# A change to a kernel

A Trainium2 kernel in Tile. Each change is traced through the code before it is run; then its result is given, and at the end why.

## The inputs

From the reference program:

~~~python
D_MODEL = 1024
BATCH = 1
SEQ = 512
DEPTH = 1
HEAD_DIM = 64
MOBA_HEADS = 8
NSA_HEADS = 8
NSA_GROUPS = 2
NSA_HPG = NSA_HEADS // NSA_GROUPS
N_HEADS_TOTAL = MOBA_HEADS + NSA_HEADS
MOBA_WIDTH = MOBA_HEADS * HEAD_DIM
NSA_WIDTH = NSA_HEADS * HEAD_DIM
NSA_KV_WIDTH = NSA_GROUPS * HEAD_DIM
MOBA_BLOCK = 256
MOBA_TOPK = 3
CMP_LEN = 32
CMP_STRIDE = 16
CMP_HIDDEN = 256
SEL_BLOCK = 64
SEL_TOPN = 16
WINDOW = 512
NUM_BUCKETS = 32
MAX_DISTANCE = 1024
Q_CHUNK = 64
EPS = 1e-6
NEG = -1e30
BIG = 1e30
SPLIT_SIZES = (MOBA_WIDTH, MOBA_WIDTH, MOBA_WIDTH, MOBA_WIDTH, NSA_WIDTH, NSA_KV_WIDTH, NSA_KV_WIDTH, NSA_KV_WIDTH, NSA_KV_WIDTH, NSA_KV_WIDTH, NSA_KV_WIDTH, 3 * NSA_HEADS, NSA_WIDTH, 2 * D_MODEL)
IN_WIDTH = sum(SPLIT_SIZES)
kernel_name = 'hybrid_moba_nsa_gated_block'
_drawn_inputs = setup_inputs
def setup_inputs(seed: int = 0) -> dict:
    key = jax.random.key(seed)
    ks = jax.random.split(key, 19)
    def normal(k, shape, s):
        return jax.random.normal(k, shape, jnp.float32) * s
    def gain(k, shape):
        return 1.0 + 0.1 * jax.random.normal(k, shape, jnp.float32)
    L = DEPTH
    flat = CMP_LEN * HEAD_DIM
    return {
        'x': normal(ks[0], (BATCH, SEQ, D_MODEL), 1.0),
        'norm_w': gain(ks[1], (L, D_MODEL)),
        'w_in': normal(ks[2], (L, D_MODEL, IN_WIDTH), D_MODEL ** -0.5),
        'q_norm_a': gain(ks[3], (L, HEAD_DIM)),
        'k_norm_a': gain(ks[4], (L, HEAD_DIM)),
        'q_norm_b': gain(ks[5], (L, HEAD_DIM)),
        'k_norm_cmp': gain(ks[6], (L, HEAD_DIM)),
        'k_norm_sel': gain(ks[7], (L, HEAD_DIM)),
        'k_norm_win': gain(ks[8], (L, HEAD_DIM)),
        'cmp_pos_k': normal(ks[9], (L, CMP_LEN, HEAD_DIM), 0.1),
        'cmp_w1_k': normal(ks[10], (L, flat, CMP_HIDDEN), flat ** -0.5),
        'cmp_w2_k': normal(ks[11], (L, CMP_HIDDEN, HEAD_DIM), CMP_HIDDEN ** -0.5),
        'cmp_pos_v': normal(ks[12], (L, CMP_LEN, HEAD_DIM), 0.1),
        'cmp_w1_v': normal(ks[13], (L, flat, CMP_HIDDEN), flat ** -0.5),
        'cmp_w2_v': normal(ks[14], (L, CMP_HIDDEN, HEAD_DIM), CMP_HIDDEN ** -0.5),
        'rel_bias': normal(ks[15], (NUM_BUCKETS, N_HEADS_TOTAL), 0.5),
        'w_branch_a': normal(ks[16], (L, MOBA_WIDTH, D_MODEL), MOBA_WIDTH ** -0.5),
        'w_branch_b': normal(ks[17], (L, NSA_WIDTH, D_MODEL), NSA_WIDTH ** -0.5),
        'w_out': normal(ks[18], (L, D_MODEL, D_MODEL), D_MODEL ** -0.5),
    }
def setup_inputs(seed=0):
    import zlib
    import numpy as np
    out = dict(_drawn_inputs(seed))
    spreads = {}
    factors = {'norm_w': 3.103,
     'q_norm_a': 8.0,
     'k_norm_a': 8.0,
     'q_norm_b': 8.0,
     'k_norm_cmp': 8.0,
     'k_norm_sel': 8.0,
     'k_norm_win': 8.0,
     'cmp_pos_k': 8.0,
     'cmp_pos_v': 7.002}
    for name, (base, spread) in spreads.items():
        noise = np.random.default_rng([zlib.crc32(name.encode()), seed]).standard_normal(out[name].shape)
        drawn = base * np.exp(spread * noise) if base else spread * noise
        out[name] = jnp.asarray(drawn.astype(out[name].dtype))
    for name, factor in factors.items():
        out[name] = (out[name] * factor).astype(out[name].dtype)
    return out
~~~

## The kernel

This version passes the check below. Parts that the changes do not touch are left out, as marked.

~~~python
import heapq
import itertools
from collections import deque
from contextlib import ExitStack
import numpy as np
import concourse.bass as bass
import concourse.tile as tile
from concourse import mybir
from concourse._compat import with_exitstack
F32 = mybir.dt.float32
F32R = mybir.dt.float32r
AF = mybir.ActivationFunctionType
ALU = mybir.AluOpType
AX = mybir.AxisListType
S = 512
D = 1024
DH = 64
P = 128
NT = S // P
KT = D // P
NEG = -1e30
EPS = 1e-6
TW = 640
NG = 16
C32 = 32
CMPH = 256
COFF, NCST = {}, 0
for _n, _w in (("ident", P), ("ii", DH), ("cmask", NT * C32), ("rowv", NT), ("hmask", 2), ("pos", 32), ("w2", 256)):
    COFF[_n] = (NCST, _w)
    NCST += _w
POFF = [0, 128, 384, 768]
WT = 560
NATT = 39
NW = 8
NRAW = 6
WGATES = False
WOUT = True
SCRATCH = 2048
NWARM = 44
LAT = 60
SHARE_A = 1.0
SHARE_F = 1.1
SHARE_C = 1.0
LAG = 20000
XR = 6000.0
MARGIN = 300
XQ = 1200
QA, KA_, VA, ZA, QB, KC, VC, KSL, VSL, KWN, VWN, GB, ZB, GM = (
    0, 512, 1024, 1536, 2048, 2560, 2688, 2816, 2944, 3072, 3200, 3328, 3352, 3864)
def tok_pieces():
    r = lambda a, n: list(range(a, a + n))
    d = {f"qk{p}": r(QA + 128 * p, 128) + r(KA_ + 128 * p, 128) for p in range(4)}
    d.update({f"v{i}": r(VA + 256 * i, 256) for i in range(2)})
    d.update({f"qb{i}": r(QB + 256 * i, 256) for i in range(2)})
    d["kb"] = r(KSL, 128) + r(KWN, 128) + r(GB, 24)
    d["vb"] = r(VSL, 128) + r(VWN, 128)
    return d
def chan_pieces():
    out = {"kc": KC, "vc": VC}
    for j in range(4):
        out[f"za{j}"] = ZA + 128 * j
        out[f"zb{j}"] = ZB + 128 * j
    for j in range(16):
        out[f"gm{j}"] = GM + 128 * j
    return out
def tok_layout():
    lay, n = {}, 0
    for name, cols in tok_pieces().items():
        lay[name] = (n, KT // 2, len(cols))
        n += KT // 2
    return lay, n
@with_exitstack
def hybrid_kernel(ctx: ExitStack, tc: tile.TileContext, x, x0, xT, wtok, wchan, gains, w1,
                  relone, wbr, wout, consts, out):
    nc = tc.nc
    cp = ctx.enter_context(tc.tile_pool(name="cp", bufs=1))
    wp = ctx.enter_context(tc.tile_pool(name="wp", bufs=NW))
    pg = ctx.enter_context(tc.tile_pool(name="pg", bufs=2, space=bass.MemoryType.PSUM))
    pss = ctx.enter_context(tc.tile_pool(name="pss", bufs=2, space=bass.MemoryType.PSUM))
    pst = ctx.enter_context(tc.tile_pool(name="pst", bufs=3, space=bass.MemoryType.PSUM))
    pso = ctx.enter_context(tc.tile_pool(name="pso", bufs=1, space=bass.MemoryType.PSUM))
    drp = ctx.enter_context(tc.tile_pool(name="drp", bufs=1, space=bass.MemoryType.DRAM))
    ET = mybir.EngineType
    ctx.enter_context(tc.manual_schedule(engines={ET.PE, ET.DVE, ET.Activation, ET.Pool, ET.SP}))
    uid = [0]
    def nm(s):
        uid[0] += 1
        return f"{s}{uid[0]}"
    now = [0.0]
    heap, seq = [], itertools.count()
    free = {"A": 1900.0, "D": 0.0, "P": 800.0, "Q": 400.0}
    OUT = {"A": 105, "D": 85, "P": 30}
    done, marked = {}, {}
    ap_ = ctx.enter_context(tc.tile_pool(name="att", bufs=NATT))
    sp = ctx.enter_context(tc.tile_pool(name="sp", bufs=2))
    RES = {"g": (pg, 2), "s": (pss, 2), "t": (pst, 3), "o": (pso, 1), "sb": (sp, 3), "gmt": (sp, 3), "nraw": (sp, 4),
           "ph": (sp, 3), "P": (sp, 2), "p0": (sp, 2), "T": (sp, 2), "pf": (sp, 2)}
    held = {k: [] for k in RES}
    waiters = {k: [] for k in RES}
    owner, keep = {}, []
    ENG = {"A": nc.scalar, "D": nc.vector, "d": nc.vector, "P": nc.gpsimd, "p": nc.gpsimd}
    lock = {"d": 0.0, "P": 0.0}
    def ca(n):
        return 93 + 0.834 * n
    def cap(n):
        return 51 + 0.834 * n
    def cd(n):
        return 65 + 1.045 * n
    def cg(n):
        return 180 + 2.08 * n
    def cm(n):
        return 4.5 + 0.4427 * n
    def either(n):
        return {"d": cd(n), "P": cg(n)}
    def ends(k, t, n):
        t = max(t, free[k.upper()])
        if k in lock:
            o = lock["d" if k == "P" else "P"]
            return max(t + n, o + n - 55 if o > t else 0.0)
        return (max(t, lock["d"]) if k == "p" else t) + n
    class Chain:
        def __init__(c, t=None, held=False):
            c.t = now[0] if t is None else t
            c.q = deque()
            c.held = held
        def start(c, t):
            c.t, c.held = t, False
            if c.q:
                c.push()
        def push(c):
            heapq.heappush(heap, (c.t, next(seq), c))
        def do(c, cost, fn, frees=None, slot=None):
            c.q.append((cost, fn, frees, slot))
            if len(c.q) == 1 and not c.held:
                c.push()
            return c
        def mark(c, *names):
            def f():
                for n in names:
                    done[n] = c.t
                    for fn in marked.pop(n, ()):
                        fn()
            return c.do(None, f)
        @staticmethod
        def after_mark(name, fn):
            if name in done:
                fn()
            else:
                marked.setdefault(name, []).append(fn)
        def call(c, fn):
            return c.do(None, fn)
        def step(c):
            cost, fn, frees, slot = c.q[0]
            if slot:
                t = room(slot)()
                if t is None:
                    waiters[slot].append(c)
                    return
                if t > c.t:
# ... lines 160 to 164 left out
            else:
                end, k = min((ends(k, c.t, n), k) for k, n in cost.items())
                if k in lock:
                    lock[k] = end
# ... lines 169 to 176 left out
        def ready(c):
            return None if c.q or c.held else c.t
    def dma(dst, src, n, t=None):
        nc.sync.dma_start(out=dst, in_=src)
        free["Q"] = max(free["Q"], (now[0] if t is None else t) + 1000) + max(450, n * P / 360)
        return free["Q"] + 1000
    def run_until(t):
        now[0] = max(now[0], t)
        while heap and heap[0][0] <= now[0]:
            heapq.heappop(heap)[2].step()
    def alloc(tag, name, shape=(P, 512), dt=F32):
        pool, n = RES[tag]
        t = pool.tile(list(shape), dt, name=nm(name), tag=tag, bufs=n)
        keep.append(t)
        h = held[tag]
        if len(h) >= n:
            h.remove(min((z for z in h if z[0] is not None), key=lambda z: z[0]))
        owner[id(t)] = o = [None, tag]
        h.append(o)
        return t
    def psum(tag, name, dt=F32):
        return alloc(tag, name, dt=dt)
    def release(t, when=None):
        o = owner[id(t)]
        o[0] = now[0] if when is None else when
        for c in waiters[o[1]]:
            c.t = max(c.t, o[0])
            c.push()
        waiters[o[1]].clear()
    def room(*tags):
        def f():
            r = 0.0
            for tag in tags:
                if len(held[tag]) >= RES[tag][1]:
                    t = [z[0] for z in held[tag] if z[0] is not None]
                    if not t:
                        return None
                    r = max(r, min(t))
            return r
        return f
    def need(*names):
        def f():
            t = [done.get(n) for n in names]
            return None if None in t else max(t)
        return f
    def all_of(*chains):
        def f():
            t = [c.ready() for c in chains]
            return None if None in t else max(t)
        return f
    class Group:
        def __init__(g, raws, outs):
            g.raws, g.outs = raws, outs
            g.uses = {}
            for o in outs:
                for z in (o,) if isinstance(o, int) else o[1:3]:
                    g.uses[z] = g.uses.get(z, 0) + 1
    class Stream:
        def __init__(w, entries, bufs, hi, lo):
            w.bufs, w.mk_hi, w.mk_lo = bufs, hi, lo
            w.raws, w.outs = [], []
            for e in entries:
# ... lines 239 to 242 left out
                else:
                    w.raws.append(e)
                    w.outs.append((None, 0, r0, o0))
            w.raw, w.out, w.chain, w.i, w.loaded, w.freed = {}, {}, {}, 0, 0, 0
            w.left, w.sums = {}, {}
        def load(w):
            i = w.loaded
            if i < len(w.raws) and i - w.freed < w.bufs:
                src, n = w.raws[i]
                t = wp.tile([P, WT], F32, name=nm("wr"), tag="wraw", bufs=NRAW)[:, :n]
                w.raw[i] = t, dma(t, src, 4 * n)
                w.loaded += 1
        def used(w, r, when=None):
            if r in w.sums:
                w.sums[r][2] -= 1
                if not w.sums[r][2]:
                    release(w.sums[r][0], when)
                return
            w.left[r] -= 1
            if not w.left[r]:
                w.freed += 1
                while w.loaded < len(w.raws) and w.loaded - w.freed < w.bufs:
                    w.load()
        def halves(w, c, i, n, raw, src):
            hi, lo = w.mk_hi()[:, :n], w.mk_lo()[:, :n]
            w.out[i] = hi, lo
            def f(e):
                if e is nc.scalar:
                    e.copy(hi, raw())
                else:
                    e.tensor_scalar(hi, raw(), 1.0, 1.0, op0=ALU.mult, op1=ALU.mult)
            c.do({"A": ca(n), "P": 78 + n}, f).mark((w, 0, i))
            c.do(either(n), lambda e: e.tensor_sub(lo, raw(), hi.bitcast(F32))).mark((w, 1, i))
            c.call(lambda: w.used(src, c.t))
        def split(w, upto):
            while len(w.chain) < min(upto, len(w.outs)):
                i = len(w.chain)
                g, k, r0, o0 = w.outs[i]
                o = 0 if g is None else g.outs[k]
                n = w.raws[r0][1]
                rs = [r0 + z for z in ((o,) if isinstance(o, int) else o[1:3]) if isinstance(z, int)]
                while w.loaded <= max(rs, default=-1):
                    assert w.loaded - w.freed < NRAW
                    w.load()
                for r in rs:
                    z = r - r0
                    w.left.setdefault(r, 1 if g is None else g.uses[z])
                if isinstance(o, int):
                    c = w.chain[i] = Chain(max(now[0], w.raw[r0 + o][1]))
                    w.halves(c, i, n, lambda t=w.raw[r0 + o][0]: t, r0 + o)
                    continue
                op, xa, xb, me, tag = o
                key = (o0, me)
                st = w.sums[key] = [None, [], g.uses.get(me, 0) + 1, None]
                c = w.chain[i] = Chain(held=True)
                ready = [max(now[0], *(w.raw[r][1] for r in rs))]
                wait = [w.sums[o0, z] for z in (xa, xb) if not isinstance(z, int)]
                get = lambda z, r0=r0, o0=o0: (w.raw[r0 + z][0] if isinstance(z, int) else w.sums[o0, z][0])
                idx = lambda z, r0=r0, o0=o0: r0 + z if isinstance(z, int) else (o0, z)
                def go(c=c, ready=ready, wait=wait):
                    if all(z[3] is not None for z in wait):
                        c.start(max(now[0], *ready, *(z[3] for z in wait)))
                def f(e, st=st, op=op, a=get(xa) if isinstance(xa, int) else xa, b=get(xb) if isinstance(xb, int) else xb,
                      get=get, tag=tag, n=n):
                    a, b = (z if not isinstance(z, str) else get(z) for z in (a, b))
                    st[0] = alloc(tag, "ws")
                    (e.tensor_add if op == "+" else e.tensor_sub)(st[0][:, :n], a, b)
                def after(c=c, st=st, xa=xa, xb=xb, idx=idx):
                    st[3] = c.t
                    for z in (xa, xb):
                        w.used(idx(z), c.t)
                    for fn in st[1]:
                        fn()
# ... lines 316 to 318 left out
                for z in pend:
                    z[1].append(go)
                if not pend:
                    go()
        def take(w, n, width):
            w.split(w.i + n)
            r = []
            for i in range(w.i, w.i + n):
                hi, lo = w.out.pop(i)
                r += [(hi[:, k:k + width], lo[:, k:k + width], w.chain[i])
                      for k in range(0, hi.shape[-1], width)]
            w.i += n
            return r
    def mm3(dst, sts, mvs, rows=1, start=True, stop=True, again=False):
        n = len(sts)
        cost = cm(dst.shape[-1]) * rows
        for k in range(0, n, rows):
            ks = range(k, k + rows)
            cs = {id(z[2]): z[2] for i in ks for z in (sts[i], mvs[i]) if z[2]}.values()
            if cs:
                yield all_of(*cs)
# ... lines 340 to 345 left out
    hh = cp.tile([P, KT, S], F32R, name="hh")
    hl = cp.tile([P, KT, S], F32R, name="hl")
    warm = cp.tile([P, 2], mybir.dt.bfloat16, name="warm")
    nc.gpsimd.memset(warm, 0.0)
    wcol = cp.tile([P, KT], F32, name="wcol")
    mhalf = cp.tile([P, 8], F32, name="mhalf")
    nc.gpsimd.memset(mhalf, -0.5)
    ones = cp.tile([P, 1], F32, name="ones")
    nc.gpsimd.memset(ones, 1.0)
    cst = cp.tile([P, NCST], F32, name="cst")
    gn = cp.tile([P, 6, DH], F32, name="gn")
    identr = cp.tile([P, P], F32R, name="identr")
    onesr = cp.tile([P, P], F32R, name="onesr")
    nc.vector.tensor_copy(onesr, ones.to_broadcast([P, P]))
    rx = cp.tile([P, NT], F32, name="rx")
    nrx = cp.tile([P, NT], F32, name="nrx")
    R = cp.tile([P, S], F32, name="R")
    nc.scalar.activation(R[:, :8], mhalf, AF.Exp)
    kcs = cp.tile([P, 2, 2, C32], F32R, name="kcs")
    gate = cp.tile([P, 24, NT], F32, name="gate")
    def cview(name):
        o, n = COFF[name]
        return cst[:, o:o + n]
# ... lines 369 to 375 left out
    def rsqrt_mean(c, dst, ss, n, w, parts=P):
        v = (lambda z: z() if callable(z) else z)
        c.do({"D": 70}, lambda e: e.tensor_scalar(v(ss), v(ss), 1.0 / n, EPS, op0=ALU.mult, op1=ALU.add))
        c.do({"p": 430 + 150 * w}, lambda e: e.tensor_tensor(v(dst), v(ss), mhalf[:parts, :w], op=ALU.pow))
    def att(name, dt=F32R):
        return ap_.tile([P, 512], dt, name=nm(name), tag="a")
# ... lines 382 to 385 left out
    def load_x(k):
        xat[k] = dma(xts[k], xT[(k - 1) * P:k * P, :], 2048)
    now[0] = 700.0
    xat[0] = dma(first[:, :S + KT], x0, 2080)
    pw = pg.tile([P, 512], F32, name="pw", tag="g")
    for _ in range(NWARM):
        nc.tensor.matmul(pw[:, :P], warm[:, :1].to_broadcast([P, P]), warm[:, :1].to_broadcast([P, P]), start=True,
                         stop=True)
    def x_split(k):
        w = w8[:, k:k + 1]
        c = Chain(xat[k])
        c.do({"A": 613}, lambda e: e.activation(hh[:, k, :], xts[k], AF.Copy, scale=w)).mark(f"xh{k}")
        c.do({"d": 666}, lambda e: e.scalar_tensor_tensor(hl[:, k, :], xts[k], w, hh[:, k, :].bitcast(F32),
                                                          op0=ALU.mult, op1=ALU.subtract),
             first if k == KT - 1 else None).mark(f"xl{k}")
    sq_sum = att("sq", F32)
    sums = Chain(0.0)
    def x_square(k):
        c, b = Chain(xat[k] + XQ), {}
        def f(e):
            b["t"] = alloc("gmt", "xsq") if k else sq_sum
            e.activation(b["t"], xts[k], AF.Square)
        def add():
            sums.do(None, lambda t=c.t: setattr(sums, "t", max(sums.t, t)))
            if k:
                sums.do(either(512), lambda e: e.tensor_add(sq_sum, sq_sum, b["t"]), lambda: b["t"])
            if k == KT - 1:
                sums.mark("sq")
        c.do({"A": ca(512)}, f, None, "gmt" if k else None).call(add)
    rx_todo = []
    def with_rx(fn):
        if "rx" in done:
            fn()
        else:
            rx_todo.append(fn)
    def x_rms():
        yield need("sq")
        yield room("o")
        ps = psum("o", "pss")
        for t in range(NT):
            nc.tensor.matmul(ps[:, t:t + 1], sq_sum[:, t * P:(t + 1) * P], ones, start=True, stop=True)
        yield 856
        c = Chain(now[0] + 230)
        c.do({"D": 70}, lambda e: e.tensor_scalar(rx, ps[:, :NT], 1.0 / D, EPS, op0=ALU.mult, op1=ALU.add), ps)
        c.do({"p": 1030}, lambda e: e.tensor_tensor(rx, rx, mhalf[:, :NT], op=ALU.pow))
        c.mark("rx").call(lambda: [fn() for fn in rx_todo])
        x_diag(c)
    def x_diag(c):
        c.call(lambda: setattr(c, "t", max(c.t, done["ident"])))
        c.do({"p": 160}, lambda e: e.tensor_scalar(nrx, rx, -1.0, 1.0, op0=ALU.mult, op1=ALU.mult))
        rh, rl = (cp.tile([P, NT], dt_, name=n_) for n_, dt_ in (("rxh", F32R), ("rxl", F32)))
# ... lines 437 to 446 left out
    def x_rows():
        yield need("dg")
        yield room("t")
        ps = psum("t", "prx")
        for i in range(2):
            nc.tensor.matmul(ps, onesr, dg[i], start=(i == 0), stop=(i == 1))
        yield cm(S) * 2
        Chain(now[0] + 230).do({"A": 478}, lambda e: e.copy(R, ps), ps).mark("R")
    tlay, _ = tok_layout()
    cnames = list(chan_pieces())
    def tok_tiles(name):
        i0, nt, n = tlay[name]
        return [(wtok[i0 + i][:, :2 * n], 2 * n) for i in range(nt)]
    def chan_tiles(name):
        return [(wchan[cnames.index(name), i], 512) for i in range(2)]
    ORDER_T = ("v0", "qk0", "qk1", "kc", "qk2", "vc", "v1", "qk3", "qb0", "kb", "vb", "za0", "za1", "qb1", "za2", "za3", "zb0", "zb1", "zb2", "zb3")
    tiles = []
# ... lines 464 to 491 left out
    W = Stream(tiles, NRAW - 1, lambda: wp.tile([P, WT], F32R, name=nm("wh"), tag="whi"),
               lambda: wp.tile([P, WT], F32R, name=nm("wl"), tag="wlo"))
    W1 = Stream([(w1[kv, q], 512) for kv in range(2) for q in range(8)], 1, lambda: att("vh"), lambda: att("vl"))
    def ahead(f):
        W.split(W.i + min(4, int(f * 4 + 0.8)))
# ... lines 497 to 526 left out
    def gemm_chan(name, emit):
        ws = W.take(2, P)
        yield need("R")
        yield room("g")
        ps = psum("g", "pgc")
        i = 0
        for c in mm3(ps, ws, [(hh[:, k, :], hl[:, k, :], None) for k in range(KT)]):
            yield c
            if not callable(c):
                i += 1
                ahead(i / KT / 2)
        emit(ps)
    def val(z):
        return z() if callable(z) else z
    def split(ch, dst, src, frees=None):
        ch.do({"A": ca(256)}, lambda e: e.copy(dst[:, :, 0, :], val(src)))
        ch.do(either(256), lambda e: e.tensor_sub(dst[:, :, 1, :], val(src), dst[:, :, 0, :].bitcast(F32)), frees)
    def norm_split(ch, dst, ps, t, g0):
        b = {}
        def f0(e):
            b["raw"] = alloc("nraw", "nraw", (P, 4, DH))
            b["xn"] = sp.tile([P, 4, DH], F32, name=nm("nxn"), tag="nxn", bufs=4)
            b["ss"] = sp.tile([P, 4], F32, name=nm("nss"), tag="nss", bufs=4)
            b["r"] = sp.tile([P, 4], F32, name=nm("nr"), tag="nr", bufs=4)
            e.activation(b["raw"], ps[:, :256].rearrange("p (h d) -> p h d", h=4), AF.Copy, scale=rx[:, t:t + 1])
        def f1(e):
            if g0 == 2:
                e.tensor_mul(b["xn"], b["xn"], gn[:, g0, :].unsqueeze(1).to_broadcast([P, 4, DH]))
            else:
                x4 = b["xn"].rearrange("p (a b) d -> p a b d", a=2)
                e.tensor_mul(x4, x4, gn[:, g0:g0 + 2, :].unsqueeze(2).to_broadcast([P, 2, 2, DH]))
# ... lines 558 to 564 left out
    def hl4(t):
        return t.rearrange("p (h s d) -> p h s d", s=2, d=DH)
    toks = {}
    def proj_norm(name, g0, tags="gggg"):
        toks[name] = [None] * NT
        def emit(t, ps):
            toks[name][t] = att(name)
            ch = Chain(now[0] + 230)
            if name == "kb":
                e_ = sp.tile([P, 24], F32, name=nm("ge"), tag="ge", bufs=4)
# ... lines 575 to 577 left out
                def g1(e):
                    e.tensor_scalar_add(e_, e_, 1.0)
                    e.reciprocal(gate[:, :, t], e_)
                ch.do({"D": 300}, g1)
            ch.mark(f"{name}.{t}")
        yield from gemm_tok(name, emit, tags)
    def proj_v(name, first=False):
        toks[name] = [None] * NT
        def emit(t, ps):
            toks[name][t] = att(name)
            ch = Chain(now[0] + 230)
            dst, src, r = hl4(toks[name][t]), ps[:, :256].rearrange("p (h d) -> p h d", d=DH), rx[:, t:t + 1]
            ch.do({"A": 358}, lambda e: e.activation(dst[:, :, 0, :], src, AF.Copy, scale=r))
            ch.do({"D": 396}, lambda e: e.scalar_tensor_tensor(
                dst[:, :, 1, :], src, r, dst[:, :, 0, :].bitcast(F32), op0=ALU.mult, op1=ALU.subtract), ps)
            ch.mark(f"{name}.{t}")
        yield from (gemm_first if first else gemm_tok)(name, emit)
    def toks_of(name):
        return need(*(f"{name}.{t}" for t in range(NT)))
    rtab = drp.tile([NG, 16, TW], F32, name="rtab")
# ... lines 598 to 609 left out
        def f():
            done["rtab"] = dma(rtab.rearrange("(two c) h v -> (c h) two v", two=2),
                               rt.unsqueeze(1).to_broadcast([P, 2, TW]), 5120)
            release(rt, now[0] + 2300)
        c.call(f)
    def load_bias(h):
        T = alloc("T", "T")
        row = rtab[0, h:h + 1, :]
        t = dma(T, bass.AP(tensor=row.tensor, offset=row.offset + P - 1,
                           ap=[[16 * TW - P // NG, NG], [-1, P // NG], [1, S]]), 2048)
        return T, t
    xws = {}
    def compress_w(kv):
        st = xws[kv] = []
        b = {}
        def emit(ps):
# ... lines 626 to 629 left out
                    def f(e, g=g, l=l, v=v):
                        if not g and not l:
                            b["X"] = alloc("gmt", "X", (P, 2, 256))
                        e.tensor_mul(b["X"][64 * l:64 * l + 64, g, :], v(ps), v(R))
                    ch.do({"D": 335}, f, ps if g and l else None, None if g or l else "gmt")
            for i8 in range(2):
                XW = att("XW", F32).rearrange("p (i g c) -> p i g c", g=2, c=C32)
# ... lines 637 to 649 left out
    def compress_h(kv):
# ... lines 651 to 664 left out
        hs = sp.tile([P, CMPH], F32, name=nm("hs"), tag="c1", bufs=1)
# ... lines 666 to 673 left out
        t1 = sp.tile([P, P], F32, name=nm("gt"), tag="c2")
# ... lines 675 to 680 left out
        G = t1
        if kv:
            yield room("gmt")
            G = alloc("gmt", "Gv", (P, 4, 4, C32))
# ... lines 685 to 688 left out
    def compress_k2(G):
# ... lines 690 to 694 left out
        kr = sp.tile([64, DH], F32, name="kr", tag="c4", bufs=1)
        sq = sp.tile([64, DH], F32, name="ksq", tag="c5", bufs=1)
        ss = sp.tile([64, 1], F32, name="kss", tag="nss", bufs=4)
        r = sp.tile([64, 1], F32, name="kr1", tag="nr", bufs=4)
        kh = sp.tile([64, 2, DH], F32, name="kh", tag="c6", bufs=1)
# ... lines 700 to 715 left out
    def compress_v2(G):
# ... lines 717 to 724 left out
        vr = sp.tile([P, 2, DH], F32, name="vr", tag="c8", bufs=1)
        vh = sp.tile([P, 2, 2, DH], F32R, name="vh", tag="c9", bufs=1)
# ... lines 727 to 736 left out
    def stack(srcs):
        pt = psum("t", "pq", F32R)
        for t in range(NT):
            nc.tensor.transpose(pt[:, t * P:(t + 1) * P], srcs[t], identr)
        return pt
    def heads(name, i):
        return [toks[name][t][:, i * P:(i + 1) * P] for t in range(NT)]
    def copy_on(e, dst, src):
        e.copy(dst, src) if e is nc.scalar else e.tensor_copy(dst, src)
    def q_stack(box, srcs):
        yield room("t")
        pt = stack(srcs)
        yield 4 * 85
        qs = att("qs")
        box.append((qs, Chain(now[0] + 230).do({"A": 478, "D": 600}, lambda e: copy_on(e, qs, pt.bitcast(F32)), pt)))
# ... lines 752 to 763 left out
                def f(e, dst=first[:, i, :], src=z[:, :P].bitcast(F32)):
                    if e is nc.scalar:
                        e.copy(dst, src)
                    else:
                        e.tensor_scalar(dst, src, 1.0, 1.0, op0=ALU.mult, op1=ALU.mult)
                c.do({"A": ca(P), "P": 78 + P}, f)
        box.append((ks, kx, c))
    class Unit:
        def __init__(u, q, ks, v, T, gate, first, last, before=None, after=None):
            u.q, u.ks, u.v, u.T, u.gate = q, ks, v, T, gate
            u.first, u.last, u.before, u.after = first, last, before, after
            u.c, u.p = {}, {}
            u.p0 = u.st = u.mate = u.both = None
        def stats(u):
            if u.st is None:
                u.st = sp.tile([P, 3, NT], F32, name=nm("sst"), tag="sst", bufs=4)
            return u.st
        def start(u):
            yield room("P")
            u.pb = alloc("P", "P", (P, 1280))
        def qk(u, b):
# ... lines 785 to 808 left out
            u.c[b] = u.soft(c, b, z)
        def bias(u, c, b, sps, frees, T, last=False):
            z, L, st = {}, P * (b + 1), u.stats()
            def f(e):
                z["sb"] = alloc("sb", "sb")
                e.tensor_tensor_reduce(z["sb"][:, :L], sps[:, :L], T[:, S - L:], scale=-1.0, scalar=3e38, op0=ALU.add,
                                       op1=ALU.min, accum_out=st[:, 0, b:b + 1])
                if last:
                    release(T, c.t)
            c.do({"D": cd(L)}, f, frees, "sb")
            return z
# ... lines 820 to 823 left out
            def f(e):
                if b == 0 and u.p0 is True:
                    u.p0 = alloc("p0", "p0", (P, P))
                e.activation(pv(), z["sb"][:, :L], AF.Exp, bias=st[:, 0, b:b + 1], scale=-1.0,
                             accum_out=st[:, 1, b:b + 1])
# ... lines 829 to 833 left out
        def tr(u, kb):
# ... lines 835 to 846 left out
            if kb < 3:
                def f(e):
                    z["t"] = alloc("ph", "ph", dt=F32R)
                    z["w"] = z["t"][:, :w], sp.tile([P, S], F32R, name=nm("pl"), tag="pl", bufs=3)[:, :w]
                    e.copy(z["w"][0], pt[:, :w])
# ... lines 852 to 854 left out
                def f(e):
                    z["t"] = alloc("pf", "pf", (P, P))
                    z["w"] = z["t"],
                    copy_on(e, z["t"], pt[:, :w])
# ... lines 859 to 879 left out
    O = [None]
# ... lines 881 to 891 left out
        def f(e):
            z["t"] = alloc("gmt", "ot", (DH, S))
            e.copy(z["t"], O[64:128, :])
        ch.do({"A": 478}, f, None, "gmt")
        def f(e):
            e.tensor_add(y[row:row + 64, :], O[0:64, :], z["t"])
            release(O, ch.t)
# ... lines 899 to 901 left out
    def y_try(k):
        if ("ys",) + k in done and ("zs",) + k in done:
            y, z, hi, lo = ys[k], zs[k], att("yh"), att("yl")
            ch = Chain(max(done[("ys",) + k], done[("zs",) + k]))
            ch.do(either(512), lambda e: e.tensor_mul(y, y, z))
            ch.do({"A": ca(512)}, lambda e: e.copy(hi, y))
            ch.do(either(512), lambda e: e.tensor_sub(lo, y, hi.bitcast(F32)))
            ch.mark(("y",) + k)
            yhl[k] = hi, lo, ch
    def moba_units():
        us = []
# ... lines 913 to 915 left out
            def pre(h=h, p=p, i=i, box=box):
                yield toks_of(f"qk{p}")
                yield toks_of(f"v{h // 4}")
                yield from q_stack(box["q"], heads(f"qk{p}", i))
                yield from k_stack(box["k"], heads(f"qk{p}", 2 + i))
                yield late
                yield need("rtab")
                yield room("T")
                box["T"] = load_bias(h)
# ... lines 925 to 928 left out
    def nsa_units(g):
        us = []
        box = {"q": [], "k": [], "c": []}
        def pre0():
# ... lines 933 to 956 left out
            m = sp.tile([P, 16], F32, name=nm("cm"), tag="cm")
            s3 = sc.rearrange("p i b c -> p (i b) c")
            bc = lambda z: z.unsqueeze(2).to_broadcast([P, 16, C32])
            den = sp.tile([P, 16], F32, name=nm("cd"), tag="cd")
# ... lines 961 to 970 left out
            def f(e):
                z["t"] = alloc("gmt", "pc", (P, NT, 4, C32))
                e.tensor_mul(z["t"].rearrange("p b i c -> p i b c"), sc, d4.unsqueeze(3).to_broadcast([P, 4, NT, C32]))
# ... lines 974 to 984 left out
        def pre1():
            yield box["pcc"].ready
            for j in range(2):
                yield room("t")
                pt = psum("t", "pct", F32R)
                for b in range(NT):
                    nc.tensor.transpose(pt[:, b * P:(b + 1) * P],
                                        box["pcs"][j][:, b].rearrange("p i s c -> p (i s c)"), identr)
                yield 4 * 85
                ch = att("ch")
                box["c"].append((ch, Chain(now[0] + 230).do({"A": 478, "D": 600}, lambda e, ch=ch, pt=pt: copy_on(
                    e, ch, pt.bitcast(F32)), pt)))
        for i in range(4):
            h = 4 * g + i
            for br in range(2):
                def before(o, i=i):
                    ch, c = box["c"][i // 2]
                    yield c.ready
                    nc.tensor.matmul(o, vz[g][:, i % 2, :], ch, start=False, stop=True)
                    yield cm(S)
                def pre(i=i, h=h, br=br):
                    if i == 0 and br == 0:
                        yield from pre0()
                    elif br == 0:
                        yield late
                        yield room("T")
                        box["T", i] = load_bias(8 + h)
                    if i == 0 and br == 1:
                        yield from pre1()
# ... lines 1014 to 1016 left out
                if br:
                    lead = us[-1][1]
                    lead.mate, u.p0 = u, True
                    lead.both = lambda: (box["both"], box["k"][1][2])
                us.append((pre, u))
        return us
    def late():
        return 0.0
    def attention():
        units = moba_units() + nsa_units(0) + nsa_units(1)
        pres = [p() for p, _ in units]
        yield from pres[0]
        yield from pres[1]
        prev = None
        def until_cost(g, n):
            if n in lates:
                return
            for v in g:
                if v is late:
                    lates.add(n)
                    return
                yield v
                if not callable(v):
                    return
        lates = set()
        for n in range(len(units) + 1):
            u = units[n][1] if n < len(units) else None
            nxt = pres[n + 2] if n + 2 < len(units) else iter(())
            if u:
                yield from u.start()
            for s in range(NT):
                if u:
                    yield from u.qk(NT - 1 - s)
                if prev:
                    yield from prev.tr(s)
                    if s > 1:
                        yield from prev.pv(s - 2)
                yield from until_cost(nxt, n)
            if prev:
                yield from prev.pv(2)
                yield from prev.pv(3)
            yield from nxt
            prev = u
        if WGATES:
            x_again()
    def zgate(m, j):
        z = zs[m, j] = att("zs", F32)
        def emit(ps):
            b = {}
            def f(e):
                b["t"] = alloc("gmt", "th")
                e.activation(b["t"], z, AF.Tanh, scale=0.5)
            ch = Chain(now[0] + 230).do({"D": 602}, lambda e: e.tensor_mul(z, ps, R), ps)
            ch.do({"A": ca(512)}, f, None, "gmt")
            ch.do({"d": 602}, lambda e: e.scalar_tensor_tensor(z, b["t"], 1.0, z, op0=ALU.add, op1=ALU.mult),
                  lambda: b["t"])
            ch.mark(("zs", m, j)).call(lambda: y_try((m, j)))
        yield from gemm_chan(f"z{m}{j}", emit)
    gms = {}
    def gmgate(w, j):
        t = att("gm", F32)
        def emit(ps):
            c = Chain(now[0] + 230).do({"D": 602}, lambda e: e.tensor_mul(t, ps, R), ps)
            gms[w, j] = t, c.do({"A": ca(512)}, lambda e: e.activation(t, t, AF.Tanh, scale=0.5))
        yield from gemm_chan(f"gm{8 * w + j}", emit)
    TX = {}
    def xrows(k):
        return xT[(k - 1) * P:k * P, :] if k else x0[:, :S]
    def x_again():
        for k in range(4):
            xs = []
            for i in range(2):
                t = att("xa", F32)
                c = Chain(dma(t, xrows(k + 4 * i), 2048))
                c.do({"A": 613}, lambda e, t=t, k=k, i=i: e.activation(t, t, AF.Copy, scale=wcol[:, k + 4 * i:k + 4 * i + 1]))
                xs.append((t, c))
            (x1, c1), (x2, c2) = xs
            ta, tb = att("ta", F32), att("tb", F32)
            ts = [(z, att("th"), att("tl")) for z in (ta, tb)]
            h = (slice(0, 256), slice(256, 512))
            c = Chain(held=True)
            c.do(either(256), lambda e, x1=x1, ta=ta: e.tensor_sub(ta[:, h[0]], x1[:, h[1]], x1[:, h[0]]))
            c.do(either(256), lambda e, x2=x2, ta=ta: e.tensor_sub(ta[:, h[1]], x2[:, h[1]], ta[:, h[0]]))
            c.do(either(256), lambda e, x1=x1, x2=x2, tb=tb: e.tensor_sub(tb[:, h[0]], x2[:, h[1]], x1[:, h[1]]))
            c.do(either(256), lambda e, x2=x2, ta=ta, tb=tb: e.tensor_sub(tb[:, h[1]], x2[:, h[0]], ta[:, h[1]]))
            for z, hi, lo in ts:
                c.do({"A": ca(512)}, lambda e, z=z, hi=hi: e.copy(hi, z))
                c.do(either(512), lambda e, z=z, hi=hi, lo=lo: e.tensor_sub(lo, z, hi.bitcast(F32)))
            c.mark(("T", k))
            c2.call(lambda c=c, c1=c1, c2=c2: c.start(max(c1.t, c2.t)))
            for n_ in range(4):
                _, hi, lo = ts[n_ // 2]
                TX[n_ + 1, k] = hi[:, h[n_ % 2]], lo[:, h[n_ % 2]], None
    def gate_pair(w, j):
# ... lines 1111 to 1118 left out
        def run(p_, z_, first):
            ws = W.take(1, P)
            W.split(W.i + 3)
            if first:
                yield room("g")
                ps[z_] = psum("g", "pgw")
            yield from mm3(ps[z_][:, :256], ws, mv[p_], start=first, again=not first)
        def act(z_, name, col):
            def f(e):
                if name == "c1":
                    b["u"] = alloc("gmt", "cu")
                elif name == "c5":
                    b["v"] = alloc("gmt", "c5")
                b[name] = (b["u"] if name != "c5" else b["v"])[:, col]
                e.copy(b[name], ps[z_][:, :256])
            return Chain(now[0] + 230).do({"A": ca(256)}, f, None, "gmt" if name != "u2" else None)
        yield from run(1, "a", True)
        c1 = act("a", "c1", h[0])
        yield from run(5, "b", True)
        c5 = act("b", "c5", h[0])
        yield c1.ready
        yield from run(6, "a", False)
        u2 = act("a", "u2", h[1])
        yield c5.ready
        yield from run(3, "b", False)
        yield u2.ready
        c12 = Chain(now[0] + 230).do({"D": cd(256)}, lambda e: e.tensor_add(t1[:, h[1]], b["u2"], ps["b"][:, :256]), lambda: ps["b"])
        yield from run(7, "a", False)
        c22 = Chain(now[0] + 230).do({"D": cd(256)}, lambda e: e.tensor_add(t2[:, h[1]], b["c5"], ps["a"][:, :256]),
                                     lambda: b["v"])
        yield c12.ready
        yield from run(2, "c", True)
        c = Chain(now[0] + 230).do({"D": cd(256)}, lambda e: e.tensor_add(t1[:, h[0]], b["c1"], ps["c"][:, :256]),
                                   lambda: ps["c"]).call(lambda: release(b["u"], c.t))
        c.do(either(512), lambda e: e.tensor_mul(t1, t1, R))
        gms[w, j] = t1, c.do({"A": ca(512)}, lambda e: e.activation(t1, t1, AF.Tanh, scale=0.5))
        yield c22.ready
        yield from run(4, "a", False)
        d = Chain(now[0] + 230).do({"D": cd(256)}, lambda e: e.tensor_mul(t2[:, h[0]], ps["a"][:, :256], R[:, h[0]]), lambda: ps["a"])
        d.do(either(256), lambda e: e.tensor_mul(t2[:, h[1]], t2[:, h[1]], R[:, h[1]]))
        gms[w, j + 1] = t2, d.do({"A": ca(512)}, lambda e: e.activation(t2, t2, AF.Tanh, scale=0.5))
    def branch(w, j):
# ... lines 1161 to 1171 left out
        yield gc.ready
        return Chain(max(now[0] + 230, gc.t)).do({"D": 602}, lambda e: e.scalar_tensor_tensor(
            g, g, 1.0, ps, op0=ALU.add, op1=ALU.mult), ps)
    def load_consts():
# ... lines 1176 to 1188 left out
    def gemms():
        yield from proj_v("v0", True)
        yield from proj_norm("qk0", 0, "ttto")
        yield from bias_rows()
        yield from x_rows()
        yield from proj_norm("qk1", 0)
        yield from compress_w(0)
        yield from proj_norm("qk2", 0)
        yield from compress_w(1)
        yield from proj_v("v1")
        yield from proj_norm("qk3", 0)
        yield from proj_norm("qb0", 2)
        yield from proj_norm("kb", 4)
        yield from proj_v("vb")
        yield from zgate("a", 0)
        yield from zgate("a", 1)
        yield from proj_norm("qb1", 2)
        yield from zgate("a", 2)
        yield from zgate("a", 3)
        yield from zgate("b", 0)
        yield from zgate("b", 1)
        yield from zgate("b", 2)
        yield from zgate("b", 3)
        xr = {}
        ms = []
        for j in range(8):
            yield from gmgate(0, j)
            yield from branch(0, j)
        fs = []
        for j in range(8):
            if not WGATES:
                yield from gmgate(1, j)
            elif j % 2 == 0:
                yield from gate_pair(1, j)
            if WOUT and j == 6:
                m_sums(0, fs)
                m_sums(1, fs)
            if j == 6:
                for t in range(0, NT, 2):
                    yield room("P")
                    xp = alloc("P", "xr", (P, 1280))
                    for i in range(2):
                        xr[t + i, 0] = xp[:, i * 512:(i + 1) * 512]
                        dma(xr[t + i, 0], x[(t + i) * P:(t + i + 1) * P, :512], 2048)
            ch = yield from branch(1, j)
            g0, g1, a, b = gms[0, j][0], gms[1, j][0], att("mh"), att("ml")
            ch.do(either(512), lambda e, g0=g0, g1=g1: e.tensor_add(g0, g0, g1))
            fs.append((g0, ch.mark(("m", j))))
            ch.do({"A": ca(512)}, lambda e, g0=g0, a=a: e.copy(a, g0))
            ch.do(either(512), lambda e, g0=g0, a=a, b=b: e.tensor_sub(b, g0, a.bitcast(F32)))
            ms.append((a, b, ch))
            if WOUT and j >= 6:
                m_sums(j - 4, fs)
        yield from (last_wino if WOUT else last)(ms, xr)
    mt = {}
    def m_sums(k, fs):
        (x1, _), (x2, cx) = fs[k], fs[k + 4]
        h = (slice(0, 256), slice(256, 512))
        ta, tb = att("ma", F32), att("mb", F32)
        ts = [(z, att("mh"), att("ml")) for z in (ta, tb)]
        c, d = Chain(held=True), Chain(held=True)
        c.do(either(256), lambda e: e.tensor_add(ta[:, h[0]], x1[:, h[1]], x2[:, h[1]]))
        c.do(either(256), lambda e: e.tensor_sub(ta[:, h[1]], ta[:, h[0]], x1[:, h[0]]))
        c.call(lambda: d.start(c.t))
        d.do(either(256), lambda e: e.tensor_sub(tb[:, h[0]], x1[:, h[0]], x1[:, h[1]]))
        d.do(either(256), lambda e: e.tensor_sub(tb[:, h[1]], x2[:, h[0]], ta[:, h[1]]))
        for q, (z, hi, lo) in zip((c, d), ts):
            q.do({"A": ca(512)}, lambda e, z=z, hi=hi: e.copy(hi, z))
            q.do(either(512), lambda e, z=z, hi=hi, lo=lo: e.tensor_sub(lo, z, hi.bitcast(F32)))
        def poll():
            c.start(max(now[0], done["m", k + 4]))
        Chain.after_mark(("m", k + 4), poll)
        for n_ in range(4):
            _, hi, lo = ts[n_ // 2]
            mt[n_ + 1, k] = hi, lo, (c, d)[n_ // 2], 256 * (n_ % 2)
    def last_wino(ms, xr):
# ... lines 1265 to 1267 left out
        def st(p_, t):
            if p_ in (1, 2, 4):
                r, k0 = {1: (0, 0), 2: (0, 4), 4: (2, 4)}[p_]
                z = slice((r + t) * P, (r + t + 1) * P)
                return [(a[:, z], b[:, z], ch) for a, b, ch in ms[k0:k0 + 4]]
            r = []
            for k in range(4):
                hi, lo, ch, o = mt[{5: 1, 6: 2, 7: 3, 3: 4}[p_], k]
                z = slice(o + t * P, o + (t + 1) * P)
                r.append((hi[:, z], lo[:, z], ch))
            return r
        for c in range(2):
            ps, rd = {}, {}
            def add(z_, t, r, half, end=False, free=False, c=c, ps=ps):
                xv = xr[r, half][:, c * 256:(c + 1) * 256]
                src = ps[z_, t]
                ch = Chain(now[0] + 230).do({"D": 335}, lambda e: e.scalar_tensor_tensor(
                    xv, src[:, :256], 0.25, xv, op0=ALU.mult, op1=ALU.add), src if free else None)
                if end:
                    ch.call(lambda: dma(out[r * P:(r + 1) * P, (c + 2 * half) * 256:(c + 2 * half + 1) * 256], xv, 1024))
                return ch
            for p_, z_, first in ((1, "a", True), (5, "b", True), (6, "a", False), (3, "b", False), (7, "a", False),
                                  (2, "c", True), (4, "a", False)):
                ws = W.take(2, 256)
                for t in range(2):
# ... lines 1293 to 1300 left out
                    rd[z_, t] = {1: lambda: add("a", t, t, 0), 5: lambda: add("b", t, t + 2, 1),
                                 6: lambda: add("a", t, t, 1), 3: lambda: add("b", t, t, 1, True, True),
                                 7: lambda: add("a", t, t + 2, 1, True), 2: lambda: add("c", t, t, 0, True, True),
                                 4: lambda: add("a", t, t + 2, 0, True, True)}[p_]()
    def last(ms, xr):
        for c in range(4):
            ws = W.take(4, 256)
            if c == 0:
                for t in range(NT):
                    xr[t, 1] = att("xr", F32)
                    dma(xr[t, 1], x[t * P:(t + 1) * P, 512:], 2048)
            st = [[(a[:, t * P:(t + 1) * P], b[:, t * P:(t + 1) * P], ch) for a, b, ch in ms] for t in range(NT)]
            pss_ = {}
            for t in range(NT):
                if c == 0 and t == 0:
                    for i in range(2):
                        yield room("g")
                        pss_[i] = psum("g", "po")
                        yield from mm3(pss_[i][:, :256], st[i][:7], ws[:7], stop=False)
                if t in pss_:
                    yield from mm3(pss_[t][:, :256], st[t][7:], ws[7:], start=False)
                    ps = pss_[t]
                else:
                    yield room("g")
                    ps = psum("g", "po")
                    yield from mm3(ps[:, :256], st[t], ws)
                ahead((t + 1) / NT)
                xv = xr[t, c // 2][:, (c % 2) * 256:(c % 2 + 1) * 256]
                ch = Chain(now[0] + 230).do({"D": 335}, lambda e, xv=xv, ps=ps: e.scalar_tensor_tensor(
                    xv, ps[:, :256], 0.25, xv, op0=ALU.mult, op1=ALU.add), ps)
                ch.call(lambda t=t, c=c, xv=xv: dma(out[t * P:(t + 1) * P, c * 256:(c + 1) * 256], xv, 1024))
    def cmp():
        yield from compress_h(0)
        yield from compress_h(1)
    class Run:
        def __init__(r, gen, share):
            r.gen, r.share, r.vt, r.wait, r.live = gen, share, 0.0, lambda: 0.0, True
    Chain(xat[0]).do({"p": 100}, lambda e: e.tensor_copy(wcol, w8))
    W.bufs += 1
    for k in range(1, KT):
        if k % 2:
            W.load()
        load_x(k)
    W.load()
    W.bufs -= 1
    for k in range(KT):
        x_split(k)
        x_square(k)
    Chain(XR).call(load_consts)
    now[0] = 3500.0
    A, F, C, X = Run(attention(), SHARE_A), Run(gemms(), SHARE_F), Run(cmp(), SHARE_C), Run(x_rms(), 100.0)
    runs = [X, A, F, C]
    while any(r.live for r in runs):
        live = [r for r in runs if r.live]
        ws = [(r, r.wait()) for r in live]
        ok = ([r for r, w in ws if w is not None and w + MARGIN <= now[0]] or
              [r for r, w in sorted(((r, w) for r, w in ws if w is not None and w <= now[0]), key=lambda z: z[1])[:1]])
        if not ok:
            ts = [w for _, w in ws if w is not None] + ([heap[0][0]] if heap else [])
            assert ts, "every stream waits"
            run_until(min(ts))
            continue
        r = min(ok, key=lambda q: q.vt)
        low = min(q.vt for q in ok if q is not r) if len(ok) > 1 else r.vt
        v = next(r.gen, None)
        if v is None:
            r.live = False
        elif callable(v):
            r.wait = v
        else:
            r.wait = lambda: 0.0
            r.vt = max(r.vt, low - LAG) + v / r.share
            run_until(now[0] + v)
    print("FEND",now[0])
    while heap:
        run_until(heap[0][0])
    print("ALLEND", now[0]/1000, {k:round(v/1000,1) for k,v in free.items()})
def _consts():
    i = np.arange(S)
    edges = np.array([16, 21, 27, 35, 46, 59, 77, 99, 128, 166, 216, 280, 363, 470])
    dist = S - 1 - i
    bucket = np.where(dist < 16, dist, 16 + (dist[:, None] >= edges[None, 1:]).sum(1))
    onehot = (np.arange(32)[:, None] == bucket[None, :]).astype(np.float32)
    ident = np.eye(P, dtype=np.float32)
    ii = np.concatenate([np.eye(64, dtype=np.float32)] * 2, 0)
    t = np.arange(NT)[None, :] * P + np.arange(P)[:, None]
    c = np.arange(C32)
    cmask = np.where(16 * c[None, None, :] + 31 <= t[:, :, None], 0.0, NEG).astype(np.float32)
    rowv = (t >= 31).astype(np.float32)
    hmask = (np.arange(P)[:, None] // 64 == np.arange(2)[None, :]).astype(np.float32)
    return onehot, dict(ident=ident, ii=ii, cmask=cmask.reshape(P, -1), rowv=rowv, hmask=hmask)
def _layout(inp):
    f = {k: np.asarray(v) for k, v in inp.items()}
    w_in = f["w_in"][0]
    lay, n = tok_layout()
    wtok = np.zeros((n, P, WT), np.float32)
    for name, cols in tok_pieces().items():
        i0, nt, m = lay[name]
        wtok[i0:i0 + nt, :, :2 * m] = w_in[:, cols].reshape(nt, 2, P, m).transpose(0, 2, 1, 3).reshape(nt, P, 2 * m)
    ch = lambda w: w.reshape(-1, 4, P, P).transpose(0, 2, 1, 3).reshape(-1, P, 4 * P)
    wchan = np.stack([ch(w_in[:, c:c + P]) for c in chan_pieces().values()])
    gains = np.concatenate([f[k][0] for k in ("q_norm_a", "k_norm_a", "q_norm_b", "k_norm_cmp",
                                               "k_norm_sel", "k_norm_win")])
    posT = np.stack([f[k][0].reshape(16, 2, DH).transpose(1, 2, 0).reshape(P, 16)
                     for k in ("cmp_pos_k", "cmp_pos_v")], 1)
    w1 = np.stack([f[k][0].reshape(8, 2, P, CMPH).transpose(0, 2, 1, 3).reshape(8, P, 512)
                   for k in ("cmp_w1_k", "cmp_w1_v")])
    w2 = np.stack([f[k][0].reshape(2, P, DH).transpose(1, 0, 2) for k in ("cmp_w2_k", "cmp_w2_v")], 1)
    wbr = np.stack([np.concatenate([ch(f[k][0][:, j * P:(j + 1) * P]) for k in ("w_branch_a", "w_branch_b")], 0)
                    for j in range(8)])
    wo = f["w_out"][0].reshape(4, 2, P, 4, 256).transpose(3, 0, 2, 1, 4).reshape(4, 4, P, 512)
    onehot, cd = _consts()
    cd.update(pos=posT.reshape(P, -1), w2=w2.reshape(P, -1))
    d = dict(x=f["x"][0], xT=f["x"][0].T[P:],
             x0=np.concatenate([f["x"][0].T[:P], f["norm_w"][0].reshape(KT, P).T], 1), wtok=wtok, wchan=wchan, gains=gains, w1=w1,
             relone=np.tile(np.concatenate([np.tile(f["rel_bias"], 8), onehot], 1), (2, 1)), wbr=wbr, wout=wo,
             consts=np.concatenate([cd[k] for k in COFF], 1))
    return {k: np.ascontiguousarray(v) for k, v in d.items()}
_ORDER = ["x", "x0", "xT", "wtok", "wchan", "gains", "w1", "relone", "wbr", "wout", "consts"]
def kernel(**inputs):
    import concourse.bacc as bacc
    from concourse.bass_utils import run_bass_kernel_spmd
    lay = _layout(inputs)
    nc = bacc.Bacc("TRN2", target_bir_lowering=False, num_devices=1, dynamic_dma_scratch_size=SCRATCH)
    arrays, args = {}, []
    for name in _ORDER:
        a = lay[name]
        arrays[f"in_{name}"] = a
        args.append(nc.dram_tensor(f"in_{name}", a.shape, mybir.dt.from_np(a.dtype), kind="ExternalInput").ap())
    args.append(nc.dram_tensor("out_y", (S, D), F32, kind="ExternalOutput").ap())
    with tile.TileContext(nc, schedule_with_timeline_sim=True) as tc:
        hybrid_kernel(tc, *args)
    r = run_bass_kernel_spmd(nc, [arrays], core_ids=[0])
    return r.results[0]["out_y"].reshape(1, S, D)
~~~

## The check

Each version is built for the chip and then run in the instruction-level simulator with its race detector on. The run must end, and the outputs must be finite and agree with the reference within bounds. A version can fail by a data race, a semaphore race, a deadlock, NaN or inf, wrong values, a read of memory that it has not written, or a refusal by the build. The simulator fills memory that was never written with NaN and refuses most reads of bytes that still belong to an earlier tile. Tile gives a tile its slot at its first write; tiles of one tag take their slots in the order in which the code first writes them, while other ready work may be reordered; a deadlock over slots is found when the kernel is built.

## Change 1, to the kernel above

~~~diff
--- before.py
+++ after.py
@@ -34,7 +34,7 @@
 NW = 8
 NRAW = 6
 WGATES = False
-WOUT = True
+WOUT = False
 SCRATCH = 2048
 NWARM = 44
 LAT = 60
@@ -1350,6 +1350,8 @@
     now[0] = 3500.0
     A, F, C, X = Run(attention(), SHARE_A), Run(gemms(), SHARE_F), Run(cmp(), SHARE_C), Run(x_rms(), 100.0)
     runs = [X, A, F, C]
+    idle = []
+    names = {id(A): "A", id(F): "F", id(C): "C", id(X): "X"}
     while any(r.live for r in runs):
         live = [r for r in runs if r.live]
         ws = [(r, r.wait()) for r in live]
@@ -1358,6 +1360,7 @@
         if not ok:
             ts = [w for _, w in ws if w is not None] + ([heap[0][0]] if heap else [])
             assert ts, "every stream waits"
+            idle.append((now[0], max(min(ts)-now[0],0)))
             run_until(min(ts))
             continue
         r = min(ok, key=lambda q: q.vt)
@@ -1365,13 +1368,18 @@
         v = next(r.gen, None)
         if v is None:
             r.live = False
+            print("END", names[id(r)], round(now[0]/1000,1))
         elif callable(v):
             r.wait = v
         else:
             r.wait = lambda: 0.0
             r.vt = max(r.vt, low - LAG) + v / r.share
             run_until(now[0] + v)
-    print("FEND",now[0])
+    import collections
+    h = collections.Counter()
+    for a, b in idle: h[int(a // 10000)] += b
+    print("idle/10us", {k * 10: round(v) for k, v in sorted(h.items())}, "sum", round(sum(h.values())))
+    print("FEND", now[0])
     while heap:
         run_until(heap[0][0])
     print("ALLEND", now[0]/1000, {k:round(v/1000,1) for k,v in free.items()})
~~~

### Trace

1. The diff, hunk by hunk.
 - `WOUT = False`: skips every `m_sums` call, ends `gemms` with `last(ms, xr)`, and may steer the weight list built in lines 464-491.
 - `idle = []` and `names = {...}`: Python bookkeeping only.
 - `idle.append(...)`: a number pair, no instruction.
 - `print("END", ...)`, the `Counter` and the last prints: host text, although `h`, `a`, `b`, `names` and `collections` become locals of `hybrid_kernel`.

2. Do the new locals capture a name used by a nested function? `alloc`, `m_sums` and `x_again` assign their own `h`; `load_bias(h)` takes it as a parameter; `need(*names)` and `mark(c, *names)` have their own `names`. `gate_pair` is partly left out and runs only under `WGATES`, which is False. `deque` comes from the module import. `int(a // 10000)` works on floats, and `id(r)` covers all four runs. Nothing in the text hunks reaches the chip.

3. Does the weight layout match `last`? `wo` is `reshape(4, 2, P, 4, 256).transpose(3, 0, 2, 1, 4).reshape(4, 4, P, 512)`, so tile [c, q] holds k=2q in columns 0:256 and k=2q+1 in 256:512, for output columns 256c. `W.take(4, 256)` turns four 512-wide entries into eight pieces, k=0..7. `st[t]` lists `ms[0..7]`, in the same order. The list that feeds `W` (lines 464-491) is left out, so whether it yields wout[c, 0..3] plainly when the flag is off cannot be read.

4. Is accumulation right? For c=0, t=0, `pss_[0]` and `pss_[1]` each get seven products with `stop=False`, then `st[t][7:]`, `ws[7:]` with `start=False`. Both are [P,512] F32 tiles, 2 KiB each, one bank apiece. The PSUM page of the Trainium skill says a first matmul clears bits over its own 2 KiB bank; opening the second group therefore leaves the first group's bits alone. For t=2, 3 and c=1..3 a whole group runs in one `mm3`. The body of `mm3` is partly left out.

5. Does "g" with two slots block? Both `pss_` are taken after `room("g")`, and t=0 and t=1 release them through the final `scalar_tensor_tensor` chain, whose frees entry is `ps`. At t=2 `room("g")` returns that release time. Closed by the `ps` argument ending that `do`.

6. Are `xr` entries all written before use? At j=6, t=0 and t=2 fill `xr[0..3, 0]` from two "P" tiles, columns 0:512 and 512:1024 of 1280. `last` at c=0 makes `xr[t, 1]` and loads `x[..., 512:]`. c=0, 1 use half 0; c=2, 3 use half 1, each with slice `(c % 2) * 256`. The output DMA writes all sixteen 128 by 256 blocks. DVE reads one PSUM input and one SBUF input, which is legal.

7. Could the four `xr` DMAs stall SP for a slot of tag "a" while the weights behind them are needed? At that point there remain sixteen `mh`/`ml` tiles, the last gate pair and four `xr`: about 22 of 39. The `yh`/`yl` tiles had their last matmul in `branch(1, 7)`, already emitted. The removed `m_sums` would have added 24 allocations, so pressure falls. c=0 weights are requested before these DMAs.

8. Can the weight stream spin? `load` does nothing once `loaded - freed` is 5, while the assert stops only at 6. When `take(4)` starts, earlier entries were waited on through `all_of` and each chain ends in `w.used`, so `freed` is at least `W.i`. Four entries need at most a difference of 4, below 5. Middle trip: after c=1, t=1, `ahead(0.5)` gives int(2.8)=2; after t=3 it gives 4, so the next `take(4)` splits nothing new. Tags `whi` and `wlo` hold 8: four in use plus four ahead. The ninth is split only after t=0 of the next c, when the previous c's matmuls are all emitted. It closes.

9. Which waits go with the removed `m_sums`? Only `after_mark(("m", k + 4))`; `mark` runs with an empty list. `mt` is read only by `last_wino`, which no longer runs. The mix chains still write `ms` hi and lo, and `mm3` waits on their `ch`.

10. Values: both endings scale by 0.25 and add x; the plain sum over eight k needs no combined terms, so rounding should not get worse.

11. Weighing: no printed line fails. The riskiest access is the `xr[t, 1]` read at c=2, closed by the DMA issued at c=0, which Tile tracks. The remaining doubt is the unseen weight list. The forecast is a pass.

Verdict before the run: it passes the check (chance of passing: 85 in 100).

### Result

The version passed the check.

## Why change 1 passed

A near version deadlocked:

~~~text
DeadlockException: Deadlock detected!
Tile ml1401_5732 (needed by I-5807, InstTensorTensor from kernel.py::1238) is waiting for a slot of tag 'a' of pool 'att' (bufs=39); all of that tag's slots are held by gm1037_4335, gm1098_4551, gm1156_4755, gm1215_4963, gm1293_5178, gm1307_5262, gm946_3991, gm986_4154, mh1353_5510, mh1359_5535, mh1394_5706, mh1400_5731, ml1354_5511, ml1360_5536, ml1395_5707, th1263_5142, th1265_5144, th1271_5152, th1273_5154, th1279_5162, th1281_5164, th1287_5172, th1289_5174, tl1264_5143, tl1266_5145, tl1272_5153, tl1274_5155, tl1280_5163, tl1282_5165, tl1288_5173, tl1290_5175, yh1050_4388, yh1167_4800, yh12 [cut]
[cut]
~~~

From that version to this one:

~~~diff
--- before.py
+++ after.py
@@ -34,6 +34,6 @@
 NW = 8
 NRAW = 6
-WGATES = True
-WOUT = True
+WGATES = False
+WOUT = False
 SCRATCH = 2048
 NWARM = 44
@@ -1351,4 +1351,6 @@
     A, F, C, X = Run(attention(), SHARE_A), Run(gemms(), SHARE_F), Run(cmp(), SHARE_C), Run(x_rms(), 100.0)
     runs = [X, A, F, C]
+    idle = []
+    names = {id(A): "A", id(F): "F", id(C): "C", id(X): "X"}
     while any(r.live for r in runs):
         live = [r for r in runs if r.live]
@@ -1359,4 +1361,5 @@
             ts = [w for _, w in ws if w is not None] + ([heap[0][0]] if heap else [])
             assert ts, "every stream waits"
+            idle.append((now[0], max(min(ts)-now[0],0)))
             run_until(min(ts))
             continue
@@ -1366,4 +1369,5 @@
         if v is None:
             r.live = False
+            print("END", names[id(r)], round(now[0]/1000,1))
         elif callable(v):
             r.wait = v
@@ -1372,5 +1376,9 @@
             r.vt = max(r.vt, low - LAG) + v / r.share
             run_until(now[0] + v)
-    print("FEND",now[0])
+    import collections
+    h = collections.Counter()
+    for a, b in idle: h[int(a // 10000)] += b
+    print("idle/10us", {k * 10: round(v) for k, v in sorted(h.items())}, "sum", round(sum(h.values())))
+    print("FEND", now[0])
     while heap:
         run_until(heap[0][0])
~~~

The most exposed place is the pool with `NATT = 39` slots of tag "a", drawn on by `last` through `att("xr", F32)` and by the mix through `att("mh"), att("ml")`. It holds because `WGATES = False` keeps `x_again` out; `WOUT = False` also drops the `m_sums` calls.

The message shows what the first of these flags prevents. Tile refused to build: `ml1401` found all 39 slots held. Counting the names printed gives eight th, eight tl, eight gm, four mh and three ml, which is 31; two yh names and a cut one follow, so the other eight holders are likely the second branch's yh/yl pairs.

The th/tl tiles come from `x_again`: four k, two pairs each, 16 in all, still wanted by later `gate_pair` calls. `WOUT` likely adds to it, since `m_sums` at `j == 6` and `j == 7` still reads the gm tiles in `fs`, so the first four stay held past their own mix.

The kernel before the change has `WOUT = True` and passes; `WGATES = False` protected it, sparing the 16. The rule, that tiles of one tag share `bufs` slots, comes from the code and message. Against that version, `WGATES = False` alone gives the kernel before the change, which passes; `WOUT = False` alone was not run.

On a chip. No chip run of this version is shown, and a pass in the simulator leaves that open.

The trace in hindsight. The forecast was right. Step 7 decided it, with step 8 for the weight slots. Recounted: 16 mh/ml, two gates and four `xr` make 22; four `m_sums` calls with six allocations each make 24; `ahead(0.5)` gives 2; whi and wlo stand at eight with four used and four ahead; the output is 16 blocks. Step 7 looked only at the end of the loop, not at the earlier trips where the near version jammed. Step 3 left the list in `tiles` open and step 4 the body of `mm3`; the pass settles both as checked. The removed `m_sums` waits in step 9 are settled too.

To carry over. When a flag switches between whole code paths that share one tag, count the tiles live at each trip against `bufs`, including those kept only for a reader several trips later.
